# A change to a kernel

A Trainium2 kernel in raw Bass. Each change is traced through the code before it is run; then its result is given, and at the end why.

## The inputs

From the reference program:

~~~python
D_MODEL = 1024
BATCH = 1
SEQ = 2048
DEPTH = 1
DEC_BATCH = 8
DEC_SEQ = 1
PAST_LEN = 8192
PAGE_SIZE = 128
HEAD_DIM = 64
D_MIX = D_MODEL
A_HEADS = (D_MIX // 2) // HEAD_DIM
A_KV_HEADS = 1
B_HEADS = (D_MIX - A_HEADS * HEAD_DIM) // HEAD_DIM
B_KV_HEADS = 2
IDX_HEADS = 8
IDX_DIM = 64
TOPK_MAX = 256
ROPE_DIM = HEAD_DIM // 4
IDX_ROPE_DIM = IDX_DIM // 4
ROPE_THETA = 500000.0
N_META = 16
D_FF = ((8 * D_MODEL + 3 * 256 - 1) // (3 * 256)) * 256
Q_BLOCK = 128
LN_EPS = 1e-5
ALPHA = (2.0 * DEPTH) ** 0.25
BETA = (8.0 * DEPTH) ** -0.25
FORGET_BIAS_INIT = 3.0
FORGET_W_SCALE = 0.5
IN_SIZES = (A_HEADS * HEAD_DIM, A_KV_HEADS * HEAD_DIM, A_KV_HEADS * HEAD_DIM,
            IDX_HEADS * IDX_DIM, IDX_DIM, IDX_HEADS,
            B_HEADS * HEAD_DIM, B_KV_HEADS * HEAD_DIM, B_KV_HEADS * HEAD_DIM, B_HEADS)
N_IN = sum(IN_SIZES)
kernel_name = 'hybrid_dsa_fox_decode_step'
~~~

The reference program's inputs, by name, type and shape:

~~~text
x_prompt: float32 [1, 2048, 1024]
x_sample: float32 [8, 1, 1024]
cache_a_kv: float32 [1, 640, 128, 2, 1, 64]
cache_idx_k: float32 [1, 640, 128, 64]
cache_b_kv: float32 [1, 640, 128, 2, 2, 64]
cache_b_logf: float32 [1, 640, 128, 8]
page_table: int32 [8, 64]
meta: float32 [16, 1024]
ln_emb_g: float32 [1024]
ln_emb_b: float32 [1024]
w_in: float32 [1, 1024, 2000]
b_forget: float32 [1, 8]
w_o: float32 [1, 1024, 1024]
ln1_g: float32 [1, 1024]
ln1_b: float32 [1, 1024]
w_gate: float32 [1, 1024, 2816]
w_up: float32 [1, 1024, 2816]
w_down: float32 [1, 2816, 1024]
ln2_g: float32 [1, 1024]
ln2_b: float32 [1, 1024]
~~~

## The kernel

This version passes the check below. Parts that the changes do not touch are left out, as marked.

~~~python
from contextlib import ExitStack
import numpy as np
import concourse.bass as bass
from concourse import mybir
F32 = mybir.dt.float32
F32R = mybir.dt.float32r
I32 = mybir.dt.int32
ALU = mybir.AluOpType
ACT = mybir.ActivationFunctionType
AX = mybir.AxisListType
ds = bass.ds
P = 128
# ... lines 13 to 19 left out
HD = 64
# ... lines 21 to 32 left out
AUG = HD + HEADS + 1
NEG = float(np.float32(-3.0e38))
TAKEN = float(np.float32(-3.3e38))
def wait_alone(eng, semaphore, value):
    eng.wait_ge(semaphore, value)
    if not isinstance(value, int):
        eng.nop(nofuse=True)
class Chain:
    def __init__(self, eng, sem):
        self.eng, self.sem, self.n, self.base = eng, sem, 0, 0
# ... lines 43 to 45 left out
    def wait(self):
        self.eng.wait_ge(self.sem, self.base + self.n)
    def wait_alone(self):
        wait_alone(self.eng, self.sem, self.base + self.n)
# ... lines 50 to 57 left out
def layer_norm_stats(chain, x, stats, mv):
    v = chain.eng
# ... lines 60 to 64 left out
def project(nc, X, RT, W_IN, LN_G, LN_B, BF, CONST, PN, QTA, QTB, HN, keep):
    ka_high, ka_low, ki_high, ki_low = (keep[k] for k in ("ka_high", "ka_low", "ki_high", "ki_low"))
    kbT, va, vb, ident, tri, ones = (keep[k] for k in ("kbT", "va", "vb", "ident", "tri", "ones"))
    with ExitStack() as ctx:
        def sb(name, shape, dt=F32):
            return ctx.enter_context(nc.sbuf_tensor(name, shape, dt))
        def sem(name):
            return ctx.enter_context(nc.semaphore(name))
# ... lines 73 to 128 left out
        def tiles(eng, body, chain=None, per=0):
            body(0, 0, 0)
            body(1, 1, 0)
            with eng.Fori(1, TILES // 2) as i:
# ... lines 133 to 260 left out
        def _(act):
# ... lines 262 to 288 left out
            def copy_q(t):
                if not is_first(t):
                    act.wait_ge(q_stored, 32 * t)
                for b in (0, 1, 3, 4):
                    act.wait_ge(q_ps, t * 5 + b + 1)
                    out, rows = (qaiT[:, b], P) if b < 2 else (qbT[:, b - 3], AUG)
                    if b == 3:
                        act.wait_ge(q_evac, t * 5 + 3)
                    act.activation(out.rearrange("p a b -> p (a b)"), pQ[0:rows, b % 2, :], ACT.Copy).then_inc(q_evac, 1)
# ... lines 298 to 421 left out
def wait(eng, semaphore, value):
    if not isinstance(value, int) or value > 0:
        wait_alone(eng, semaphore, value)
# ... lines 425 to 428 left out
def attend(nc, PN, QTA, QTB, MASK, MT, keep):
    ka_high, ka_low, ki_high, ki_low = (keep[k] for k in ("ka_high", "ka_low", "ki_high", "ki_low"))
    kbT, va, vb, ident = (keep[k] for k in ("kbT", "va", "vb", "ident"))
    with ExitStack() as ctx:
        def sb(name, shape, dt=F32):
            return ctx.enter_context(nc.sbuf_tensor("at_" + name, shape, dt))
        def sem(name):
            return ctx.enter_context(nc.semaphore(name))
# ... lines 437 to 456 left out
        tr = [ctx.enter_context(nc.psum_tensor(f"tr{b}", [P, 4, P], F32)) for b in range(2)]
# ... lines 458 to 469 left out
        tr_full = sem("tr_full")
        tr_copied = sem("tr_copied")
# ... lines 472 to 475 left out
        COUNTS = ("full", "relu", "acc", "topk", "ttr", "exp", "tr", "pvs", "norm")
# ... lines 477 to 552 left out
        def _(pe):
            state = dict(kind="ttr", run=0, group=0, tb=0, block=0)
            n = {k: Tally() for k in COUNTS}
            def unit(kind, n, matmuls):
                if state["kind"] != kind:
                    state["before"], state["kind"], state["run"] = state["kind"], kind, 0
                sems = {"ttr": ttr_done, "relu": relu_done}
                if state["run"] < 2 and "before" in state:
                    wait(pe, sems[state["before"]], n[state["before"]].at(state["run"] - 1))
                else:
                    wait(pe, sems[kind], n[kind].at(-1))
# ... lines 564 to 569 left out
                n[kind].add()
                state["run"] += 1
            def logits_b(g, h, W, n):
                for c, w in spans(W):
                    unit("ttr", n, [(lo, min(512, w - lo), [(qbT[:, g, h, :], kbT[0:AUG, g, c + lo:c + min(w, lo + 512)])])
                                    for lo in range(0, w, 512)])
            def split_products(kind, q, high, low, W, n):
                for c, w in spans(W):
                    unit(kind, n, [(lo, min(512, w - lo), [(q, keys[:, c + lo:c + min(w, lo + 512)]) for keys in (high, low)])
                                   for lo in range(0, w, 512)])
            def turn(n, of):
                wait(pe, tr_copied, n["tr"].at(-1))
                for h in range(4):
                    ins = pe.transpose(tr[state["tb"] % 2][:, h, :], of(h), ident[:])
                ins.then_inc(tr_full, 1)
                n["tr"].add()
                state["tb"] += 1
            def turn_sums(n, slot):
                wait(pe, tr_copied, n["tr"].at(-1))
                for c in range(2):
                    for e in range(2):
                        h = slot + 2 * c + e
                        ins = pe.matmul(tr[state["tb"] % 2][e * HD:(e + 1) * HD, c, :], rden[:, h:h + 1].to_broadcast([P, HD]),
                                        ident[:], start=True, stop=True)
                ins.then_inc(tr_full, 1)
                n["tr"].add()
                state["tb"] += 1
            def weigh(blocks, W, n, values):
                nb = W // P
                grp, bank = state["group"] % 2, state["group"] % 2
                for kb in blocks:
# ... lines 601 to 606 left out
                    copied = n["tr"].at()
# ... lines 608 to 611 left out
                    for late in ([kb - 1] if kb > 0 else []) + ([kb] if kb == nb - 1 else []):
                        wait(pe, tr_copied, copied + late - kb)
# ... lines 614 to 651 left out
        def _(act):
# ... lines 653 to 666 left out
            def copies(blocks, nb, n):
                for kb in blocks:
                    n["tr"].add()
                    wait(act, tr_full, n["tr"].at())
                    wait(act, pv_step, n["pvs"].at(-1))
                    act.activation(pT[:, n["pvs"].n % 2, :], tr[state["tb"] % 2][:].rearrange("p a b -> p (a b)"), ACT.Copy)\
                        .then_inc(tr_copied, 1)
                    n["pvs"].add()
                    state["tb"] += 1
                    if kb == nb - 1:
                        n["tr"].add()
                        wait(act, tr_full, n["tr"].at())
                        wait(act, norm_step, n["norm"].at())
                        act.activation(rsum[:], tr[state["tb"] % 2][:, 0:2], ACT.Copy).then_inc(tr_copied, 1)
# ... lines 681 to 712 left out
        def _(v):
            state = dict(group=0, out=0)
            n = {k: Tally() for k in COUNTS}
            def logits(W, n, bias, h, read):
                grp = state["group"] % 2
                if h == 0:
                    wait(v, tr_full, read)
# ... lines 720 to 736 left out
            def normalise(first, n, t, g):
                wait(v, pv_step, weighed(t, g))
                wait(v, tr_copied, turned(t, g))
# ... lines 740 to 812 left out
def mix_out(nc, MT, HN, W_O, LN_G, LN_B, H1T, keep):
    ident = keep["ident"]
    with ExitStack() as ctx:
        def sb(name, shape, dt=F32):
            return ctx.enter_context(nc.sbuf_tensor(name, shape, dt))
        def sem(name):
            return ctx.enter_context(nc.semaphore(name))
# ... lines 820 to 846 left out
        def run(eng, body):
# ... lines 848 to 852 left out
            with eng.Fori(0, turns) as i:
# ... lines 854 to 946 left out
def feed_forward(nc, H1T, W_GATE, W_UP, W_DOWN, LN_G, LN_B, Y, keep):
    ident = keep["ident"]
    with ExitStack() as ctx:
        def sb(name, shape, dt=F32):
            return ctx.enter_context(nc.sbuf_tensor("ff_" + name, shape, dt))
        def sem(name):
            return ctx.enter_context(nc.semaphore("ff_" + name))
# ... lines 954 to 996 left out
        def run(eng, start, hidden, down, rows, ahead):
# ... lines 998 to 1006 left out
            def loop(g, part, grows, first, last, cols):
                with eng.Fori(first, last) as i:
# ... lines 1009 to 1013 left out
            def block(g, r, half):
                if rows:
                    rows(g, r, half, min(P, GCOLS - r * P), n)
# ... lines 1017 to 1060 left out
        def _(pool):
            pool.memset(eps[:], EPS).then_inc(eps_set, 1)
            def rows(g, r, half, m, n):
# ... lines 1064 to 1066 left out
            run(pool, lambda g, n: None, None, None, rows, lambda g, n: None)
            pool.wait_ge(y_stored, 16 * GROUPS * BLOCKS)
        @block.tensor
        def _(pe):
# ... lines 1071 to 1096 left out
            def rows(g, r, half, m, n):
# ... lines 1098 to 1107 left out
            run(pe, start, hidden, down, rows, lambda g, n: None)
        @block.scalar
        def _(act):
# ... lines 1111 to 1134 left out
            def rows(g, r, half, m, n):
# ... lines 1136 to 1143 left out
            run(act, start, hidden, down, rows, ahead)
        @block.vector
        def _(v):
# ... lines 1147 to 1173 left out
            def rows(g, r, half, m, n):
# ... lines 1175 to 1197 left out
            run(v, start, hidden, down, rows, ahead)
# ... lines 1199 to 1207 left out
def decode(nc, PN, PAGES, CACHE_A, CACHE_I, CACHE_B, CACHE_LF, CONST, PMOD, EXPAND, OWN, SEQS, SC, MT, keep):
    ident, ones = keep["ident"], keep["ones"]
    with ExitStack() as ctx:
        def sb(name, shape, dt=F32):
            return ctx.enter_context(nc.sbuf_tensor("de_" + name, shape, dt))
        def sem(name):
            return ctx.enter_context(nc.semaphore("de_" + name))
        after = sb("after", [P, P])
# ... lines 1216 to 1235 left out
        ties = sb("ties", [P, SPLIT_W])
        cand = sb("cand", [P, 1], I32)
        miss = sb("miss", [P, 1], I32)
        count = sb("count", [P, 1])
        left = sb("left", [P, 1])
        kv = sb("kv", [P, 4, NB, 1024])
        lf = sb("lf", [P, 4, NB, RUN_B * HEADS])
        suffix = sb("suffix", [P, RUN_B, NB * HEADS])
        lf_all = sb("lf_all", [P, NB * HEADS])
        lf_later = sb("lf_later", [P, NB * HEADS])
        bias = sb("bias", [P, RUN_B, NB, 32])
        kT = sb("kT", [P, 8, 512])
        relu = sb("relu", [P, 2, 2, 512])
        relu_new = sb("relu_new", [P, 2])
        m_now = sb("m_now", [P, 2])
        neg_m = sb("neg_m", [P, 2])
        fall = sb("fall", [P, 2])
        shrink = sb("shrink", [P, 2])
        den_now = sb("den_now", [P, 2])
        m_old = {k: sb(f"m_old_{k}", [P, 2]) for k in "ba"}
        den = {k: sb(f"den_{k}", [P, 2]) for k in "ba"}
        o = {k: sb(f"o_{k}", [P, 2, w]) for k, w in (("b", P), ("a", HD))}
        sampT = sb("sampT", [P, 8, NB])
        relu_all = relu[:].rearrange("p a b c -> p (a b c)")
        keys_all = kT[:].rearrange("p a b -> p (a b)")
        new = relu_all[0:NB, 0:N_IN]
        prob = relu_all[:, 0:1024].rearrange("p (u n) -> p u n", u=2)
        pT = relu_all[:, 1024:1536].rearrange("p (a u r j h) -> p a u r j h", a=2, u=2, r=4, j=4)
        twice = keys_all[:, 0:6 * P].rearrange("p (x e d) -> p x e d", x=6, e=2)
        pages = keys_all[:, 3072:3072 + NB * 28].bitcast(I32)
        flat = keys_all[0:NB]
        st_i = flat[:, 0:1024].rearrange("p (h e d) -> p h e d", h=HEADS, e=2)
        st_b = flat[:, 1024:2048].rearrange("p (h e d) -> p h e d", h=HEADS, e=2)
        st_w = flat[:, 2048:2048 + P].rearrange("p (j h) -> p j h", j=4)
        S = ctx.enter_context(nc.psum_tensor("de_S", [P, 4, 512], F32))
        tr = ctx.enter_context(nc.psum_tensor("de_tr", [P, 2, 512], F32))
        po = ctx.enter_context(nc.psum_tensor("de_po", [P, 512], F32))
        pw = ctx.enter_context(nc.psum_tensor("de_pw", [P, 512], F32))
        total, later_ps, new_ps = pw[:, 0:1], pw[:, 64:128], pw[:, 256:264]
        const_here = sem("const_here")
        runs_done = sem("runs_done")
        zeroed = sem("zeroed")
        staged = sem("staged")
        cleared = sem("cleared")
        new_ps_done = sem("new_ps_done")
        new_copied = sem("new_copied")
        v_new_ps = sem("v_new_ps")
        dots_ps = sem("dots_ps")
        relu_new_done = sem("relu_new_done")
        state_set = sem("state_set")
        i_here = [sem(f"i_here{p}") for p in range(4)]
        b_here = [sem(f"b_here{p}") for p in range(4)]
# ... lines 1288 to 1293 stand in the diff
        i_scored = sem("i_scored")
        lf_step = sem("lf_step")
        later_done = sem("later_done")
        bias_done = sem("bias_done")
        bias_used = sem("bias_used")
        qk = sem("qk")
        m_step = sem("m_step")
        m_done = sem("m_done")
        exp_done = sem("exp_done")
        pv_done = sem("pv_done")
        upd = sem("upd")
        o_done = sem("o_done")
        topk_step = sem("topk_step")
        total_ps = sem("total_ps")
        moved = sem("moved")
        last = sem("last")
        last_ps = sem("last_ps")
        sampled = sem("sampled")
        stored = sem("stored")
        GROUPS_I = 16
        STEPS = 32
        ADD_UPS = BITS + 2
        def of_group(G):
            return G // 4, G // 2 % 2, G % 2
        def kind(n):
            return "b" if n < 16 else "a"
        def unit_i(G, j):
            return 1 + 4 * G + j
        def unit_k(n, u, j):
# ... lines 1323 to 1328 stand in the diff
        def counted(k):
            return 3 * k + 2 if k < BITS else (3 * BITS + 2 if k == BITS else 3 * BITS + 4)
        def later_value(n):
            return n + 1
        block = ctx.enter_context(nc.Block())
        @block.sync
        def _(sp):
            sp.dma_start(pages, PAGES).then_inc(const_here, 16)
            sp.dma_start(pmod[:], PMOD).then_inc(const_here, 16)
            sp.dma_start(new, PN[SROW:SROW + NB, :]).then_inc(const_here, 16)
            sp.dma_start(own[:], OWN).then_inc(const_here, 16)
            sp.dma_start(expand[:], EXPAND).then_inc(const_here, 16)
            sp.dma_start(after[:], CONST[3]).then_inc(const_here, 16)
            sp.dma_start(same[:], SEQS[0]).then_inc(const_here, 16)
            sp.dma_start(sooner[:], SEQS[1]).then_inc(const_here, 16)
            sp.wait_ge(i_scored, GROUPS_I + 1)
            sp.dma_start(SC, scores).then_inc(moved, 16)
            sp.wait_ge(moved, 16)
            sp.dma_start(spread[:], SC.rearrange("b (c n) -> (b c) n", n=SPLIT_W)).then_inc(moved, 16)
            sp.wait_ge(topk_step, 3 * BITS + 8)
            sp.dma_start(SC.rearrange("b (c n) -> (b c) n", n=SPLIT_W), chosen[:]).then_inc(moved, 16)
            sp.wait_ge(moved, 48)
            sp.dma_start(scores, SC).then_inc(moved, 16)
            sp.wait_ge(sampled, 6)
            row = (TILES - 1) * P
            with nc.allow_non_contiguous_dma(reason="eight columns of each chunk"):
                sp.dma_start(MT[row:row + P, :].rearrange("p (c n) -> p c n", n=P)[:, :, N_META:N_META + NB], sampT[:])\
                    .then_inc(stored, 16)
            sp.wait_ge(stored, 16)
            sp.wait_ge(moved, 64)
        @block.gpsimd
        def _(pool):
            pool.memset(flat[:, 1024:2048 + P], 0.0).then_inc(zeroed, 1)
            pool.memset(w_sel[:], 0.0).then_inc(zeroed, 1)
            pool.memset(lf_later[:], 0.0).then_inc(zeroed, 1)
            def gather(to, rows, at, signal):
                pool.indirect_dma_start(to, None, rows, bass.IndirectOffsetOnAxis(ap=at, axis=0)).then_inc(signal, 16)
            pool.wait_ge(runs_done, 3)
            for c in range(4):
                for b in range(NB):
                    gather(kv[:, c, b, :], CACHE_I, runs_i[:, b, c:c + 1], i_here[c])
                if c == 0:
                    pool.memset(bias[:], 0.0).then_inc(zeroed, 1)
                    pool.memset(suffix[:, RUN_B - 1, :], 0.0).then_inc(zeroed, 1)
            for s in range(16):
                at = s % 4
                if s < 4:
                    pool.wait_ge(tr_full, unit_i(4 * s + 3, 3) + 1)
                else:
                    pool.wait_ge(pv_done, s - 3)
                for b in range(NB):
                    gather(kv[:, at, b, :], CACHE_B, runs_b[:, b, 15 - s:16 - s], b_here[at])
                    gather(lf[:, at, b, :], CACHE_LF, runs_b[:, b, 15 - s:16 - s], b_here[at])
            for c in range(8):
                at = c % 4
                pool.wait_ge(pv_done, 13 + c if c < 4 else 16 + 2 * (c - 3))
                for b in range(NB):
                    gather(kv[:, at, b, :], CACHE_A, runs_a[:, b, c:c + 1], a_here[at])
# ... lines 1387 to 1393 stand in the diff
            pe.wait_ge(const_here, 8 * 16)
            pe.wait_ge(staged, 6)
            small = ident[0:NB, 0:NB]
            for h in range(HEADS):
                at = slice(h * NB, (h + 1) * NB)
                pe.transpose(tr[:, 0, 0:64][:, at], st_i[:, h].rearrange("p e d -> p (e d)"), small)
                pe.transpose(tr[:, 0, 64:128][:, at], st_b[:, h].rearrange("p e d -> p (e d)"), small)
                pe.transpose(tr[0:HD, 0, 128:192][:, at], new[:, QA + h * HD:QA + (h + 1) * HD], small)
            pe.transpose(tr[0:HD, 0, 192:200], new[:, KI:KI + HD], small)
            pe.transpose(tr[0:HD, 0, 200:208], new[:, KA:KA + HD], small)
            pe.transpose(tr[:, 0, 208:216], new[:, KB:KB + P], small)
            pe.transpose(tr[:, 0, 216:224], st_w.rearrange("p j h -> p (j h)"), small).then_inc(tr_full, 1)
            for u in range(2):
                pe.matmul(po[:, u * P:(u + 1) * P], expand[:, u, :], new[:, VB:VB + P], start=True, stop=True)
            for u in range(2):
                ins = pe.matmul(po[:, 256 + u * HD:256 + (u + 1) * HD], expand[:, u, :], new[:, VA:VA + HD], start=True, stop=True)
            ins.then_inc(v_new_ps, 1)
            pe.wait_ge(cleared, 2)
            pe.wait_ge(tr_copied, 1)
            pe.wait_ge(new_copied, 8)
            for b in range(NB):
                rows = slice(32 * (b % 4), 32 * (b % 4) + HEADS)
                pe.matmul(new_ps[rows, b // 4:b // 4 + 1], q_i[0:HD, b, :], kn_i[:, b:b + 1], start=True, stop=True)
                ins = pe.matmul(new_ps[rows, 2 + b // 4:3 + b // 4], q_b[:, b, :], kn_b[:, b:b + 1], start=True, stop=True)
            ins.then_inc(dots_ps, 1)
            pe.wait_ge(relu_new_done, 1)
            pe.wait_ge(state_set, 3)
            for u in range(2):
                ins = pe.matmul(new_ps[0:NB, 6:7], w_sel[:, u, :], relu_new[:, u:u + 1], start=(u == 0), stop=(u == 1))
            ins.then_inc(dots_ps, 1)
            def turn_i(G):
                c, hf, u = of_group(G)
                if G % 4 == 0:
                    pe.wait_ge(i_here[c], 16 * NB)
                for j in range(4):
                    keys = kv[:, c, 4 * u + j, 512 * hf:512 * (hf + 1)]
                    turn(unit_i(G, j), 4, lambda r: keys[:, r * P:(r + 1) * P])
            def products_i(G):
                c, hf, u = of_group(G)
                pe.wait_ge(tr_copied, unit_i(G, 3) + 1)
                if G >= 2:
                    pe.wait_ge(i_relu, G - 1)
                for j in range(4):
                    for g in range(2):
                        half = slice(g * HD, (g + 1) * HD)
                        ins = pe.matmul(S[32 * j:32 * j + HEADS, 2 * (G % 2) + g, :], q_i[half, 4 * u + j, :],
                                        kT[half, 4 * (G % 2) + j, :], start=True, stop=True)
                ins.then_inc(i_qk, 1)
            def weigh_i(G):
                u = G % 2
                pe.wait_ge(i_relu, G + 1)
                if u == 0:
# ... lines 1446 to 1449 left out
                ins.then_inc(i_w, 1)
            for G in range(GROUPS_I + 2):
                if G < GROUPS_I:
                    turn_i(G)
                if 1 <= G <= GROUPS_I:
                    products_i(G - 1)
                if G >= 2:
                    weigh_i(G - 2)
            def add_up(k):
                pe.wait_ge(topk_step, counted(k))
                pe.matmul(total, (sooner if k == BITS + 1 else same)[:], count[:], start=True, stop=True).then_inc(total_ps, 1)
            def open_b(n):
                pe.wait_ge(lf_step, 4 * (n + 1))
                if n == 0:
                    pe.wait_ge(i_scored, GROUPS_I + 1)
                pe.matmul(later_ps, after[:], lf_all[:], start=True, stop=False)
                pe.matmul(later_ps, ones[:], lf_later[:], start=False, stop=True).then_inc(later_done, 1)
                pe.wait_ge(bias_done, n + 1)
                if n < 2:
                    pe.wait_ge(i_relu, GROUPS_I)
                else:
                    pe.wait_ge(exp_done, n - 1)
                for u in range(2):
                    for r in range(RUN_B):
                        heads = bias[:, r, 4 * u:4 * u + 4, :].rearrange("p j h -> p (j h)")
                        ins = pe.matmul(S[:, 2 * (n % 2) + u, r * P:(r + 1) * P], heads, ident[:], start=(r == 0), stop=False)
                ins.then_inc(bias_used, 1)
            def open_a(n):
                c, hf = (n - 16) // 2, n % 2
                pe.wait_ge(moved, 64)
                pe.wait_ge(exp_done, n - 1)
                if n == 16:
                    for u in range(2):
                        pe.matmul(new_ps[:, 4 + u:5 + u], expand[:, u, :], scores[:, NEW:NEW + 1], start=True, stop=False)
                        for j in range(4):
                            b = 4 * u + j
                            ins = pe.matmul(new_ps[32 * j:32 * j + HEADS, 4 + u:5 + u], q_a[:, b, :], kn_a[:, b:b + 1],
                                            start=False, stop=True)
                    ins.then_inc(dots_ps, 1)
                two = scores[:, 2 * c * SPLIT_W:(2 * c + 2) * SPLIT_W].rearrange("b (c n) -> b c n", n=SPLIT_W)[:, :, 0:SPLIT_W - 1]
                keys = two.rearrange("b c (p r) -> b r c p", r=RUN_A)[:, 4 * hf:4 * hf + 4]
                for u in range(2):
                    pe.matmul(S[:, 2 * (n % 2) + u, :], expand[:, u, :], keys, start=True, stop=False)
            def turn_k(n, u):
                if kind(n) == "b":
                    at, off, step, w = n % 4, 0, 256, P
                    pe.wait_ge(b_here[at], 16 * 2 * NB * (n // 4 + 1))
                else:
                    c = (n - 16) // 2
                    at, off, step, w = c % 4, 512 * (n % 2), P, HD
                    pe.wait_ge(a_here[at], 16 * NB * (c // 4 + 1))
                for j in range(4):
# ... lines 1502 to 1508 stand in the diff
                                    start=False, stop=True)
                if u == 1:
                    ins.then_inc(qk, 1)
            def turn_p(n):
                pe.wait_ge(exp_done, n + 1)
                for u in range(2):
                    turn(unit_p(n, u), 4, lambda r: prob[:, u, r * P:(r + 1) * P])
            def weigh(n):
                if kind(n) == "b":
# ... lines 1518 to 1524 stand in the diff
                        for j in range(4):
                            ins = pe.matmul(po[32 * j:32 * j + HEADS, u * P:u * P + w], pT[:, n % 2, u, r, j, :],
                                            kv[:, at, 4 * u + j, off + r * step:off + r * step + w], start=(r == 0), stop=(r == 3))
                ins.then_inc(pv_done, 1)
            def front(n):
                (open_b if kind(n) == "b" else open_a)(n)
                turn_k(n, 0)
                turn_k(n, 1)
            front(0)
            products(0, 0)
            products(0, 1)
            for n in range(STEPS):
                sums = slots(n)
                if n + 1 < STEPS:
                    front(n + 1)
                for k in sums[0:1]:
                    add_up(k)
                if n + 1 < STEPS:
                    products(n + 1, 0)
                turn_p(n)
                if n + 1 < STEPS:
                    products(n + 1, 1)
                for k in sums[1:2]:
                    add_up(k)
                weigh(n)
# ... lines 1550 to 1556 stand in the diff
        @block.scalar
        def _(act):
            def copy_keys(unit, slot, rows):
                act.wait_ge(tr_full, unit + 1)
                act.activation(kT[0:rows, slot, :], tr[0:rows, unit % 2, :], ACT.Copy).then_inc(tr_copied, 1)
            act.wait_ge(tr_full, 1)
            act.wait_ge(zeroed, 3)
            def heads(at, rows):
                return tr[0:rows, 0, at:at + 64].rearrange("p (h b) -> p b h", h=HEADS)
            act.activation(q_i[:], heads(0, P), ACT.Copy).then_inc(new_copied, 1)
            act.activation(q_b[:], heads(64, P), ACT.Copy, scale=HD ** -0.5).then_inc(new_copied, 1)
            act.activation(q_a[:], heads(128, HD), ACT.Copy, scale=HD ** -0.5).then_inc(new_copied, 1)
            act.activation(kn_i[:], tr[0:HD, 0, 192:200], ACT.Copy).then_inc(new_copied, 1)
            act.activation(kn_a[:], tr[0:HD, 0, 200:208], ACT.Copy).then_inc(new_copied, 1)
            act.activation(kn_b[:], tr[:, 0, 208:216], ACT.Copy).then_inc(new_copied, 1)
            for u in range(2):
                act.activation(w_sel[:, u, 4 * u:4 * u + 4], tr[:, 0, 216 + 4 * u:220 + 4 * u], ACT.Copy).then_inc(new_copied, 1)
            act.wait_ge(new_copied, 8)
            act.sem_inc(tr_copied, 1)
            act.wait_ge(dots_ps, 1)
            act.activation(relu_new[:], new_ps[:, 0:2], ACT.Relu, scale=HD ** -0.5 * HEADS ** -0.5).then_inc(relu_new_done, 1)
            def relu_i(G):
                act.wait_ge(i_qk, G + 1)
                if G >= 2:
                    act.wait_ge(i_w, G - 1)
                act.activation(relu[:, G % 2], S[:, 2 * (G % 2):2 * (G % 2) + 2, :], ACT.Relu, scale=HD ** -0.5 * HEADS ** -0.5)\
                    .then_inc(i_relu, 1)
            for G in range(GROUPS_I + 1):
                if G < GROUPS_I:
                    for j in range(4):
# ... lines 1587 to 1595 stand in the diff
                    act.wait_ge(tr_full, unit_p(n - 1, 1) + 1)
                    act.wait_ge(o_done, n)
                act.activation(shrink[:], fall[:], ACT.Exp)
                for u in range(2):
                    ins = act.activation(prob[:, u, :], S[:, 2 * (n % 2) + u, :], ACT.Exp, bias=neg_m[:, u:u + 1],
                                         accum_out=den_now[:, u:u + 1])
                ins.then_inc(exp_done, 1)
            def copy_p(n):
                if n >= 2:
                    act.wait_ge(pv_done, n - 1)
                for u in range(2):
                    unit = unit_p(n, u)
# ... lines 1608 to 1621 stand in the diff
                g, u = (None, x) if x < 2 else divmod(x - 2, 2)
                first, count_h, c0 = (0, HEADS, 0) if g is None else (4 * g, 4, 4 + 2 * g)
                got = tr[:, x // 3, (x % 3) * P:(x % 3 + 1) * P].rearrange("p (j h) -> p h j", j=4)
                for e in range(2):
                    rows = slice(e * HD, (e + 1) * HD)
                    ins = act.activation(sampT[rows, c0:c0 + count_h // 2, 4 * u:4 * u + 4],
                                         got[rows, first + e:first + count_h:2, :], ACT.Copy)
                ins.then_inc(sampled, 1)
        @block.vector
        def _(v):
            v.memset(S[:], 0.0).then_inc(cleared, 1)
            v.memset(pw[:], 0.0).then_inc(cleared, 1)
            v.wait_ge(const_here, 8 * 16)
            for k, (at, n, units) in enumerate(((0, 16, PAGE // RUN_B), (NB * 16, 8, PAGE // RUN_A), (NB * 24, 4, PAGE // RUN_I))):
                cols = slice(at, at + NB * n)
                v.tensor_scalar(runs[:, cols], pages[:, cols], float(units), pmod[:, k:k + 1], ALU.mult, ALU.add).then_inc(runs_done, 1)
            v.wait_ge(zeroed, 3)
            of_i = new[:, QI:QI + 512].rearrange("p (h d) -> p h d", d=HD)
            of_b = new[:, QB:QB + 512].rearrange("p (h d) -> p h d", d=HD)
            for e in range(2):
                v.tensor_copy(st_i[:, :, e, :], of_i).then_inc(staged, 1)
                v.tensor_copy(st_b[:, 4 * e:4 * e + 4, e, :], of_b[:, 4 * e:4 * e + 4, :]).then_inc(staged, 1)
            v.tensor_tensor(st_w[:, :, 0:HEADS], new[:, WI:WI + HEADS].unsqueeze(1).to_broadcast([NB, 4, HEADS]),
                            own[:].unsqueeze(2).to_broadcast([NB, 4, HEADS]), ALU.mult).then_inc(staged, 1)
            v.tensor_tensor(lf_later[0:NB].rearrange("p (b h) -> p b h", b=NB),
                            new[:, FL:FL + HEADS].unsqueeze(1).to_broadcast([NB, NB, HEADS]),
                            ident[0:NB, 0:NB].unsqueeze(2).to_broadcast([NB, NB, HEADS]), ALU.mult).then_inc(staged, 1)
            v.memset(work[:], 0.0).then_inc(cleared, 1)
            v.wait_ge(cleared, 3)
            v.memset(scores, NEG).then_inc(cleared, 1)
            for k in "ba":
                v.memset(den[k][:], 1.0).then_inc(cleared, 1)
            v.wait_ge(v_new_ps, 1)
            v.tensor_copy(o["b"][:], po[:, 0:256].rearrange("p (u n) -> p u n", u=2)).then_inc(state_set, 1)
            v.tensor_copy(o["a"][:], po[:, 256:384].rearrange("p (u n) -> p u n", u=2)).then_inc(state_set, 1)
            v.wait_ge(dots_ps, 1)
            v.wait_ge(relu_new_done, 1)
            v.tensor_copy(m_old["b"][:], new_ps[:, 2:4]).then_inc(state_set, 1)
            v.wait_ge(dots_ps, 2)
            v.wait_ge(cleared, 6)
            v.tensor_copy(scores[:, NEW:NEW + 1], new_ps[0:NB, 6:7]).then_inc(i_scored, 1)
            for G in range(1, GROUPS_I, 2):
                c, hf, _ = of_group(G)
                v.wait_ge(i_w, G + 1)
                to = scores[:, 4 * c * SPLIT_W:(4 * c + 4) * SPLIT_W].rearrange("b (c n) -> b c n", n=SPLIT_W)[:, :, 0:SPLIT_W - 1]
                to = to.rearrange("b c (p r g) -> b c p r g", r=8, g=2)
                for g in range(2):
                    for r in range(4):
                        ins = v.tensor_copy(to[:, :, :, 4 * hf + r, g],
                                            (po if g == 0 else pw)[0:NB, r * P:(r + 1) * P].rearrange("b (c p) -> b c p", c=4))
                    ins.then_inc(i_scored, 1)
            def sum_lf(n):
# ... lines 1674 to 1703 left out
            def peak(n):
                k = kind(n)
# ... lines 1706 to 1716 left out
                if n:
                    v.wait_ge(exp_done, n)
                v.tensor_tensor(fall[:], m_old[k][:], m_now[:], ALU.subtract).then_inc(m_step, 1)
                v.tensor_scalar(neg_m[:], m_now[:], -1.0, None, ALU.mult).then_inc(m_step, 1)
                v.wait_ge(m_step, 4 * n + 4)
                v.tensor_copy(m_old[k][:], m_now[:]).then_inc(m_done, 1)
            def update(n):
                k, w = kind(n), P if kind(n) == "b" else HD
                done = (min(n + 1, 15) if n < 16 else 15) + 2 * n
                v.wait_ge(exp_done, n + 1)
                v.tensor_tensor(den[k][:], den[k][:], shrink[:], ALU.mult).then_inc(upd, 1)
                v.wait_ge(upd, done + 1)
                v.tensor_tensor(den[k][:], den[k][:], den_now[:], ALU.add).then_inc(upd, 1)
                v.wait_ge(upd, done + 2)
                v.wait_ge(pv_done, n + 1)
                if n:
                    v.wait_ge(o_done, n)
                for u in range(2):
                    ins = v.scalar_tensor_tensor(out=o[k][:, u], in0=o[k][:, u], scalar=shrink[:, u:u + 1],
                                                 in1=po[:, u * P:u * P + w], op0=ALU.mult, op1=ALU.add)
                ins.then_inc(o_done, 1)
            least = cand[:].bitcast(F32)
            def counts(k):
                if k < BITS:
                    if k == 0:
                        v.wait_ge(moved, 32)
                        v.memset(cand[:], 0).then_inc(topk_step, 1)
                    v.wait_ge(topk_step, 3 * k + 1)
                    count_at_least(v, chosen[:], spread[:], cand[:], count[:]).then_inc(topk_step, 1)
                elif k == BITS:
                    v.wait_ge(topk_step, 3 * BITS + 1)
                    v.tensor_scalar(chosen[:], spread[:], least, 0.0, ALU.is_gt, ALU.add, accum_out=count[:]).then_inc(topk_step, 1)
                else:
                    v.wait_ge(topk_step, 3 * BITS + 3)
                    v.tensor_scalar(chosen[:], spread[:], least, 0.0, ALU.is_equal, ALU.add, accum_out=count[:]).then_inc(topk_step, 1)
            def decide(k):
                v.wait_ge(total_ps, k + 1)
                if k < BITS:
                    judge(v, k, total, miss[:]).then_inc(topk_step, 1)
                    v.wait_ge(topk_step, 3 * k + 3)
                    next_candidate(v, k, miss[:], cand[:]).then_inc(topk_step, 1)
                elif k == BITS:
                    v.tensor_scalar(left[:], total, -1.0, float(TOPK), ALU.mult, ALU.add).then_inc(topk_step, 1)
                else:
                    done = 3 * BITS + 4
                    v.wait_ge(topk_step, done)
                    v.tensor_tensor_scan(ties[:], chosen[:], chosen[:], total, ALU.add, ALU.max).then_inc(topk_step, 1)
                    v.wait_ge(topk_step, done + 1)
                    v.scalar_tensor_tensor(out=ties[:], in0=ties[:], scalar=left[:], in1=chosen[:], op0=ALU.is_gt, op1=ALU.mult)\
                        .then_inc(topk_step, 1)
                    v.wait_ge(topk_step, done + 2)
                    v.scalar_tensor_tensor(out=chosen[:], in0=spread[:], scalar=least, in1=ties[:], op0=ALU.is_lt, op1=ALU.add)\
# ... lines 1769 to 1776 stand in the diff
                    sum_lf(n + 1)
                    make_bias(n + 1)
                for k in sums[0:1]:
                    counts(k)
                peak(n)
                for k in sums[0:1]:
                    decide(k)
                for k in sums[1:2]:
                    counts(k)
# ... lines 1786 to 1791 stand in the diff
            for k in "ab":
                v.reciprocal(den[k][:], den[k][:]).then_inc(state_set, 1)
            v.wait_ge(state_set, 6)
            v.wait_ge(o_done, STEPS)
            for u in range(2):
                for g, k in ((None, "a"), (0, "b"), (1, "b")):
                    x = u if g is None else 2 + 2 * g + u
                    of = o[k][:, u, (g or 0) * HD:((g or 0) + 1) * HD]
                    v.tensor_scalar(twice[:, x], of.unsqueeze(1).to_broadcast([P, 2, HD]), den[k][:, u:u + 1], None, ALU.mult)\
                        .then_inc(last, 1)
def build_program(nc, a, o):
    def scratch(name, shape):
        return nc.dram_tensor(f"dram_{name}", shape, F32, kind="Internal").ap()
    QTA = scratch("QTA", [ROWS, 8 * P])
    QTB = scratch("QTB", [TILES * AUG, 8 * P])
    HN = scratch("HN", [ROWS, D])
    MT = scratch("MT", [ROWS, D])
    H1T = scratch("H1T", [D, ROWS])
    SC = scratch("SC", [NB, SPLIT * SPLIT_W])
    PN, Y = o["PN"], o["Y"]
    with ExitStack() as consts:
        ident = consts.enter_context(nc.sbuf_tensor("ident", [P, P], F32))
        ones = consts.enter_context(nc.sbuf_tensor("ones", [P, P], F32))
        with ExitStack() as prompt:
            def sb(name, shape):
                return prompt.enter_context(nc.sbuf_tensor(name, shape, F32))
            split = {n: prompt.enter_context(nc.sbuf_tensor(n, [P, ROWS], F32R)) for n in ("ka_high", "ka_low", "ki_high", "ki_low")}
            keep = dict(split, ident=ident, ones=ones, tri=sb("tri", [P, P]),
                        kbT=sb("kbT", [P, 2, ROWS]), va=sb("va", [P, TILES, HD]), vb=sb("vb", [P, TILES, 2, HD]))
            project(nc, a["x_rows"], a["rope"], a["w_in"], a["ln_emb_g"], a["ln_emb_b"], a["b_forget"], a["matrices"],
                    PN, QTA, QTB, HN, keep)
            attend(nc, PN, QTA, QTB, a["mask"], MT, keep)
        keep = dict(ident=ident, ones=ones)
        decode(nc, PN, a["pages"], a["cache_a"], a["cache_i"], a["cache_b"], a["cache_lf"], a["matrices"], a["pmod"],
               a["expand"], a["own"], a["sequences"], SC, MT, keep)
        mix_out(nc, MT, HN, a["w_o"], a["ln1_g"], a["ln1_b"], H1T, keep)
        feed_forward(nc, H1T, a["w_gate"], a["w_up"], a["w_down"], a["ln2_g"], a["ln2_b"], Y, keep)
def shape_constants():
    pos = np.zeros(ROWS, np.float32)
    pos[:TOTAL] = np.arange(TOTAL)
    pos[TOTAL:ALL] = PAST
    half = ROPE // 2
    inv = (np.float32(500000.0) ** (-np.arange(half, dtype=np.float32) / np.float32(half))).astype(np.float32)
    angle = (pos[:, None] * inv).astype(np.float32).astype(np.float64)
    cos, sin = np.cos(angle).astype(np.float32), np.sin(angle).astype(np.float32)
    square = np.ones((P, P), np.float32)
    expand = np.zeros((NB, 2, P), np.float32)
    for b in range(NB):
        expand[b, b // 4, 32 * (b % 4):32 * (b % 4) + HEADS] = 1.0
    seq, chunk = np.arange(P) // SPLIT, np.arange(P) % SPLIT
    same = seq[:, None] == seq[None, :]
    behind = np.arange(2 * ROWS)[None, :] - ROWS > np.arange(P)[:, None]
# ... lines 1844 to 1857 left out
def kernel(x_prompt, x_sample, cache_a_kv, cache_idx_k, cache_b_kv, cache_b_logf, page_table, meta, ln_emb_g, ln_emb_b,
# ... lines 1859 to 1873 left out
    ins = {n[3:]: nc.dram_tensor(n, x.shape, mybir.dt.from_np(x.dtype), kind="ExternalInput").ap() for n, x in arrays.items()}
    outs = {n: nc.dram_tensor(f"out_{n}", shape, F32, kind="ExternalOutput").ap() for n, shape in (("PN", (ROWS, N_IN)), ("Y", (ROWS, D)))}
# ... lines 1876 to 1878 left out
    def rows(first, last, c0, c1, *shape):
        return np.ascontiguousarray(pn[first:last, c0:c1]).reshape(shape)
    n = N_SAMPLE
    return (y[N_META:TOTAL][None], y[TOTAL:ALL][:, None],
            rows(0, TOTAL, KA, KA + 2 * HD, 1, 1, TOTAL, 2, 1, HD), rows(0, TOTAL, KI, KI + HD, 1, 1, TOTAL, HD),
            rows(0, TOTAL, KB, KB + 4 * HD, 1, 1, TOTAL, 2, 2, HD), rows(0, TOTAL, FL, FL + HEADS, 1, 1, TOTAL, HEADS),
            rows(TOTAL, ALL, KA, KA + 2 * HD, 1, n, 1, 2, 1, HD), rows(TOTAL, ALL, KI, KI + HD, 1, n, 1, HD),
            rows(TOTAL, ALL, KB, KB + 4 * HD, 1, n, 1, 2, 2, HD), rows(TOTAL, ALL, FL, FL + HEADS, 1, n, 1, HEADS))
~~~

## The check

Each version is built for the chip and then run in the instruction-level simulator with its race detector on. The run must end, and the outputs must be finite and agree with the reference within bounds. A version can fail by a data race, a semaphore race, a deadlock, NaN or inf, wrong values, a read of memory that it has not written, or a refusal by the build. The simulator fills memory that was never written with NaN and refuses most reads of bytes that still belong to an earlier tile.

## Change 1, to the kernel above

~~~diff
--- before.py
+++ after.py
@@ -1288,6 +1288,7 @@
         a_here = [sem(f"a_here{p}") for p in range(4)]
         tr_full = sem("tr_full")
         tr_copied = sem("tr_copied")
+        tr_copied_v = sem("tr_copied_v")
         i_qk = sem("i_qk")
         i_relu = sem("i_relu")
         i_w = sem("i_w")
@@ -1323,6 +1324,22 @@
             return 1 + 4 * GROUPS_I + (8 * n + (2 * (n - 1) if n else 0)) + 4 * u + j
         def unit_p(n, u):
             return unit_k(n + 1, 0, 0) + 8 + u if n + 1 < STEPS else unit_k(n, 0, 0) + 10 + u
+        def count_copies():
+            place, by_act, by_v = {}, 1 + 4 * GROUPS_I, 0
+            for unit in range(by_act):
+                place[unit] = tr_copied, unit + 1
+            for n in range(STEPS + 1):
+                for j in range(4 if n < STEPS else 0):
+                    by_act, by_v = by_act + 1, by_v + 1
+                    place[unit_k(n, 0, j)] = tr_copied, by_act
+                    place[unit_k(n, 1, j)] = tr_copied_v, by_v
+                for u in range(2 if n else 0):
+                    by_act += 1
+                    place[unit_p(n - 1, u)] = tr_copied, by_act
+            return place
+        place = count_copies()
+        def copied(eng, unit):
+            eng.wait_ge(*place[unit])
         def slots(n):
             first = SLOTS * (n - 1)
             return [k for k in range(first, first + SLOTS) if 0 <= k < ADD_UPS]
@@ -1387,7 +1404,8 @@
         @block.tensor
         def _(pe):
             def turn(unit, count, of, rows=P):
-                pe.wait_ge(tr_copied, unit - 1)
+                if unit > 1:
+                    copied(pe, unit - 2)
                 for r in range(count):
                     ins = pe.transpose(tr[0:rows, unit % 2, r * P:(r + 1) * P], of(r), ident[:])
                 ins.then_inc(tr_full, 1)
@@ -1502,7 +1520,7 @@
                     keys = kv[:, at, 4 * u + j, :]
                     turn(unit_k(n, u, j), 4, lambda r: keys[:, off + r * step:off + r * step + w], w)
             def products(n, u):
-                pe.wait_ge(tr_copied, unit_k(n, u, 3) + 1)
+                copied(pe, unit_k(n, u, 3))
                 q, rows = (q_b, P) if kind(n) == "b" else (q_a, HD)
                 for j in range(4):
                     ins = pe.matmul(S[32 * j:32 * j + HEADS, 2 * (n % 2) + u, :], q[:, 4 * u + j, :], kT[0:rows, 4 * u + j, :],
@@ -1518,7 +1536,7 @@
                     at, off, step, w = n % 4, P, 256, P
                 else:
                     at, off, step, w = (n - 16) // 2 % 4, 512 * (n % 2) + HD, P, HD
-                pe.wait_ge(tr_copied, unit_p(n, 1) + 1)
+                copied(pe, unit_p(n, 1))
                 pe.wait_ge(o_done, n)
                 for u in range(2):
                     for r in range(4):
@@ -1550,7 +1568,7 @@
                 for k in sums[2:3]:
                     add_up(k)
             pe.wait_ge(last, 6)
-            pe.wait_ge(tr_copied, unit_p(STEPS - 1, 1) + 1)
+            copied(pe, unit_p(STEPS - 1, 1))
             for x in range(6):
                 pe.transpose(tr[:, x // 3, (x % 3) * P:(x % 3 + 1) * P], twice[:, x].rearrange("p e d -> p (e d)"), ident[:])\
                     .then_inc(last_ps, 1)
@@ -1587,9 +1605,9 @@
                         copy_keys(unit_i(G, j), 4 * (G % 2) + j, P)
                 if G >= 1:
                     relu_i(G - 1)
-            def copy_all(n, u):
+            def copy_all(n):
                 for j in range(4):
-                    copy_keys(unit_k(n, u, j), 4 * u + j, P if kind(n) == "b" else HD)
+                    copy_keys(unit_k(n, 0, j), j, P if kind(n) == "b" else HD)
             def exps(n):
                 act.wait_ge(m_done, n + 1)
                 if n:
@@ -1608,14 +1626,11 @@
                     act.wait_ge(tr_full, unit + 1)
                     act.activation(pT[:, n % 2, u], tr[:, unit % 2, :].rearrange("p (r j h) -> p r j h", r=4, j=4)[:, :, :, 0:HEADS],
                                    ACT.Copy).then_inc(tr_copied, 1)
-            copy_all(0, 0)
-            copy_all(0, 1)
+            copy_all(0)
             for n in range(STEPS):
                 if n + 1 < STEPS:
-                    copy_all(n + 1, 0)
+                    copy_all(n + 1)
                 exps(n)
-                if n + 1 < STEPS:
-                    copy_all(n + 1, 1)
                 copy_p(n)
             for x in range(6):
                 act.wait_ge(last_ps, 3 if x < 3 else 6)
@@ -1769,8 +1784,15 @@
                         .then_inc(topk_step, 1)
                     v.wait_ge(topk_step, done + 3)
                     v.tensor_scalar(chosen[:], chosen[:], FAR, None, ALU.mult).then_inc(topk_step, 1)
+            def copy_keys(n):
+                rows = P if kind(n) == "b" else HD
+                for j in range(4):
+                    unit = unit_k(n, 1, j)
+                    v.wait_ge(tr_full, unit + 1)
+                    v.tensor_copy(kT[0:rows, 4 + j, :], tr[0:rows, unit % 2, :]).then_inc(tr_copied_v, 1)
             sum_lf(0)
             make_bias(0)
+            copy_keys(0)
             for n in range(STEPS):
                 sums = slots(n)
                 if n + 1 < 16:
@@ -1786,6 +1808,8 @@
                     decide(k)
                 for k in sums[2:3]:
                     counts(k)
+                if n + 1 < STEPS:
+                    copy_keys(n + 1)
                 update(n)
                 for k in sums[2:3]:
                     decide(k)
~~~

### Trace

1. Hunks in order.
 - Semaphore `tr_copied_v` is added.
 - `count_copies`, `place` and `copied` are added. They map each `tr` unit to a semaphore (`tr_copied` or `tr_copied_v`) and a value.
 - `turn`: the wait before rewriting PSUM `tr` bank `unit % 2` becomes `copied(pe, unit - 2)`.
 - `products`, `weigh` and the tail: their waits go through `copied`.
 - Scalar: `copy_all(n)` now copies only u=0, into `kT` slots 0..3. The second call, after `exps(n)`, is removed.
 - Vector: `copy_keys(n)` copies the u=1 units from `tr` to `kT` slots 4..7. It is called once before the loop and once per trip but the last, before `update(n)`.

2. Do the unit numbers and counts agree? `unit_k(0,0,0)` = 65, so n=0 uses 65..72, n=1 uses 73..80, and `unit_p(0,u)` = 81, 82. n=2 uses 83..90 and `unit_p(1,u)` = 91, 92. `unit_k(31,0,0)` = 65+248+60 = 373, `unit_p(30,u)` = 381, 382 and `unit_p(31,u)` = 383, 384.
 In `place`, `by_act` starts at 65, which is one `sem_inc` plus 64 indexer copies. Units 65..68 then get `tr_copied` 66..69, units 69..72 get `tr_copied_v` 1..4, units 73..76 get 70..73, units 77..80 get v 5..8, and units 81, 82 get 74, 75.
 The scalar queue runs `copy_all(0)`, `copy_all(1)`, `exps(0)`, `copy_p(0)`, `copy_all(2)`, which is the same order. Each semaphore is incremented by one engine only, so no value can be met by a different engine's increment. The counts close.

3. Can a `tr` bank be overwritten or shared while it is being read? Unit 87 writes bank 1 after the copy of 85 by scalar. Unit 89 writes bank 1 after the copy of 87 by vector. Unit 91 waits for 89 (vector), and 93 waits for 91 (scalar). A reader waits `tr_full >= unit + 1`, and the bank's next writer waits for that reader. Scalar on 86 and vector on 87 use different banks. `copied(pe, unit - 2)` closes this.

4. Is the new vector copy legal and are its bytes written? `v.tensor_copy(kT[0:rows, 4 + j, :], tr[0:rows, unit % 2, :])` has one fp32 PSUM input and an fp32 SBUF output, which the Trainium skill's PSUM page allows for VectorE. For kind "a", `rows` is 64 and `turn` also writes 64 rows. All 512 columns are written by the four transposes.

5. Can the copy overwrite `kT` slots 4..7 while they are in use? `products(n, 1)` is issued before `front(n + 1)`, and the TensorE page states that matmuls complete in program order. The `tr_full` value from a later transpose therefore follows those reads. `products_i(15)` likewise precedes unit 69. The SBUF reuse closes.

6. First trip, n=0. Vector runs `make_bias(0)`, then `copy_keys(0)` for units 69..72. PE's `front(0)` needs `bias_done` 1 and `i_scored` 17, both supplied before that copy. Unit 71 waits for v >= 1, which the copy of 69 gives.
 Then PE enters `front(1)`: units 73..76 go to scalar, and 77 and 78 follow the scalar copies of 75 and 76. Unit 79 waits for v >= 5, the copy of 77 in `copy_keys(1)`.
 On vector at n=0, `slots(0)` is `range(-SLOTS, 0)` filtered by `0 <= k`, so it is empty. There is no `counts` or `decide`. `peak(0)` depends on the products already issued before the PE loop, and then `copy_keys(1)` runs. The first trip moves on, and `turn_p(0)` with `exp_done` 1 follows.

7. Second trip, n=1. `slots(1)` starts at 0. The value of `SLOTS` is in lines left out, but with no positive value the top-k additions would never be issued at all, so `sums[0:1]` is [0].
 Vector order at n=1: `counts(0)`, `peak(1)`, `decide(0)`, the remaining counts and decides, then `copy_keys(2)`.
 `decide(0)` begins with `v.wait_ge(total_ps, k + 1)`, which is `total_ps >= 1`. The printed increment of `total_ps` is in PE's `add_up(k)`.

8. Where does PE issue `add_up(0)`? The loop reads `front(n + 1)` first, then `for k in sums[0:1]: add_up(k)`. At n=1 `front(2)` runs `turn_k(2, 0)` (units 83..86) and `turn_k(2, 1)` (units 87..90).
 Unit 83 needs `copy_p(0)`, and 84 likewise. Units 85 to 88 need the scalar copies 83 to 86, which come from `copy_all(2)` ahead of `exps(1)`. Unit 89 needs `copied(pe, 87)`. By step 2's count, unit 87 is v's ninth copy, so PE waits `tr_copied_v >= 9`.
 That copy is the first in `copy_keys(2)`, which stands after `decide(0)` on the vector queue.

9. Does any other path release the circle? PE is stopped at unit 89 and has not reached `add_up(0)`. Vector is stopped in `decide(0)` with `tr_copied_v` at 8. Both engines run their wait instructions in program order. The reorder the TensorE page states is only a pull-ahead of LDWEIGHTS, so the matmul of `add_up(0)` cannot pass the blocked transpose.
 Scalar cannot help: it can finish `copy_all(2)` and perhaps `exps(1)`, but its next `copy_p(1)` waits `tr_full >= unit_p(1, 0) + 1` = 92, behind unit 89 on PE. No scalar line increments `tr_copied_v` or `total_ps`.
 Sync and gpsimd do not raise either semaphore in the printed lines.

10. Why did the earlier order escape this? The u=1 copies stood on scalar after `exps(n)`, which waits `m_done >= n + 1`. `peak(n)` signals that before `decide`. PE could then finish `front(2)` without vector passing `decide(0)`. The move to vector adds exactly this dependency. Sums are also nonempty at n=2 and after, with the same ordering, but n=1 already stops.

11. Remaining places. The tail waits for `unit_p(31, 1)`, and its `tr` rewrites follow it. Earlier vector reads are already behind PE's waits on 379 and 380 before units 381 and 382. `twice` lies in `kT` columns 0..767 and is written after `o_done` reaches `STEPS`. Neither place is reached, and neither adds a fault.

12. Forecast. Races, operands and counts all close. The cycle at n=1 does not depend on timing: PE unit 89 waits for vector's copy of 87, vector waits in `decide(0)` for `total_ps`, and PE issues that addition only after unit 90. The run is expected to stop there in a deadlock.

Verdict before the run: it deadlocks (chance of passing: 2 in 100).

### Result

The version deadlocked.

~~~text
DeadlockException: Deadlock detected!
simulate(): machine quiescent with 58 timeline(s) still parked — deadlock:
  core 0 I-18235: parked on SemWait { wait: SyncWait { sync_type: semaphore, id: 187, ant_name: Some("de_topk_step"), wait_mode: sem_ge_imm, wait_value: Some(104), wait_reg: None }, receive_overhead_ns: 0 }
  core 0 I-18593: parked on SemWait { wait: SyncWait { sync_type: semaphore, id: 184, ant_name: Some("de_pv_done"), wait_mode: sem_ge_imm, wait_value: Some(2), wait_reg: None }, receive_overhead_ns: 8 }
  core 0 I-20156: parked on SemWait { wait: SyncWait { sync_type: semaphore, id: 171, ant_name: Some("de_tr_copied_v"), wait_mode: sem_ge_imm, wait_value: Some(9), wait_reg: None }, receive_overhead_ns: 29 }
  core 0 I-23626: parked on SemWait { wait: SyncWait { sync_type: sema
~~~

## Trying a fix

Steps 8 and 9 found it: the message's `de_tr_copied_v` 9 is PE's wait there; `de_topk_step` 104 and `de_pv_done` 2 park sync and gpsimd, and the rest is cut. `copy_keys(n + 1)` must precede every `decide`, since `sums[1:2]` also follows `products(n + 1, 1)`.

~~~diff
--- before.py
+++ after.py
@@ -1802,4 +1802,6 @@
                     counts(k)
                 peak(n)
+                if n + 1 < STEPS:
+                    copy_keys(n + 1)
                 for k in sums[0:1]:
                     decide(k)
@@ -1809,6 +1811,4 @@
                 for k in sums[2:3]:
                     counts(k)
-                if n + 1 < STEPS:
-                    copy_keys(n + 1)
                 update(n)
                 for k in sums[2:3]:
~~~

After `peak(n)`, vector supplies unit 87's copy, so PE finishes `front(2)` and issues `add_up(0)`. Copies keep their order, so `place` still holds, and `m_done` is signalled before vector can block. The new risk is trip 15, where `copy_keys(16)` waits behind `open_a` and `moved` 64; the additions likely end before that, because PE already needed them there. A race hidden by the early stop remains possible, but no printed line shows one. Chance of passing: 90 in 100.

The patched version passed the check.

The run confirms that the moved call ends the deadlock and the check finds no second fault behind it; the patched version was not run on a chip. The patch cures the fault and gives up no part of the change. It puts each trip's first two `decide` calls, and the `counts` calls after the first `decide`, behind all four copies; through PE's order those totals already depended on at least the first two copies. The forecast's "likely" about trip 15 is settled by the printed order: in the passing kernel PE already reached trip 15's `add_up` calls only after `open_a(16)`, whose wait for `moved` 64 needs every addition. No other printed place needs mending.

## Why change 1 failed

A queue that runs in order may not hold a signal's producer behind a wait that can be released only after that signal's consumer has received it. Before the change the copies stood on the scalar queue, which waits for no top-k total.

A chip would hang too (not run): the Trainium skill's "TensorE: Matmul & The Clock Gate" gives TensorE only an LDWEIGHTS pull-ahead and VectorE strict FIFO, and its debugging page names unsatisfiable waits as a cause of hangs.

The trace in hindsight. Steps 8 and 9 decided it. Step 10 is false in "Sums are also nonempty at n=2 and after": `0 <= k < ADD_UPS` bounds the slots. All the additions must be issued before `open_a(16)`, which waits for `moved` 64 in trip 15, so later trips have none.

Step 7 is also wrong to put all the remaining decides before `copy_keys(2)`: in the failing version the `decide` of `sums[2:3]` stands after `update(n)`, behind the copies. The verdict does not change, since `decide(0)` alone closes the cycle.

Step 7 rested on `SLOTS`, which is left out, and inferred it positive; `peak` is partly left out too. The results fit both. The patched version settles that the split counting of steps 2 and 3 passes the check; it settles nothing about a chip.

To carry over. When a copy moves to another engine's queue, check every wait queued ahead of it there: its signal must not depend, directly or through other engines, on an instruction that the copy's consumer engine issues only after waiting for that copy.
